# A change to a kernel

A Trainium2 kernel in Tile. Each change is traced through the code before it is run; then its result is given, and at the end why.

## The inputs

From the reference program:

~~~python
D_MODEL = 1024
BATCH = 1
SEQ = 512
DEPTH = 2
N_BRANCHES = 4
BRANCH_WIDTH = 256
HEAD_DIM = 64
N_HEADS = BRANCH_WIDTH // HEAD_DIM
N_IDX_HEADS = 4
IDX_DIM = 32
TOPK_MAX = 256
CONV_WIDTH = 3
CHUNK = 128
N_GROUPS = 4
GROUP_DIM = BRANCH_WIDTH // N_GROUPS
Q_BLOCK = 128
PLE_DIM = 256
ROPE_THETA = 10000.0
EPS = 1e-6
IDX_W_SCALE = (N_IDX_HEADS * IDX_DIM) ** -0.5
IN_SPLITS = (
    BRANCH_WIDTH, BRANCH_WIDTH, BRANCH_WIDTH,
    N_IDX_HEADS * IDX_DIM, IDX_DIM, N_IDX_HEADS,
    BRANCH_WIDTH, BRANCH_WIDTH, BRANCH_WIDTH,
    BRANCH_WIDTH, BRANCH_WIDTH, BRANCH_WIDTH,
    BRANCH_WIDTH, BRANCH_WIDTH,
    N_BRANCHES * BRANCH_WIDTH,
    N_BRANCHES * D_MODEL,
)
IN_COLS = sum(IN_SPLITS)
kernel_name = "hybrid_dsa_conv_stickbreak_gmlp_block"
_first_inputs = setup_inputs
_narrow_inputs = setup_inputs
~~~

The reference program's inputs, by name, type and shape:

~~~text
x: float32 [1, 512, 1024]
p: float32 [2, 1, 512, 256]
positions: int32 [1, 512]
g_pre: float32 [2, 1024]
w_in: float32 [2, 1024, 8100]
conv_w: float32 [2, 3, 256]
conv_b: float32 [2, 256]
ln_g: float32 [2, 256]
ln_b: float32 [2, 256]
w_spatial: float32 [2, 4, 128, 128]
b_spatial: float32 [2, 4, 128]
b_merge: float32 [2, 4096]
w_branch: float32 [2, 4, 256, 1024]
w_out: float32 [2, 1024, 1024]
g_post: float32 [2, 1024]
w_ple: float32 [2, 256, 1024]
w_ple_gate: float32 [2, 1024, 1024]
~~~

## The kernel

This version passes the check below. Parts that the changes do not touch are left out, as marked.

~~~python
import math
from collections import deque
from contextlib import ExitStack
import numpy as np
import concourse.bass as bass
import concourse.tile as tile
from concourse import mybir
from concourse._compat import with_exitstack
from concourse.masks import make_identity
F32 = mybir.dt.float32
F32R = mybir.dt.float32r
I32 = mybir.dt.int32
AF = mybir.ActivationFunctionType
ALU = mybir.AluOpType
L = 2
S = 512
D = 1024
P = 128
NT = S // P
KT = D // P
W = 256
PLE = 256
# ... lines 23 to 26 left out
QK_SCALE = 64 ** -0.5
MASKED = -3.0e38
TAKEN = -3.4028234663852886e38
BETWEEN = -3.2e38
FAR = -1.0e30
OFF = {}
_o = 0
for _n, _w in (("aq", 256), ("ak", 256), ("av", 256), ("iq", 128), ("ik", 32), ("iw", 4),
               ("bb", 256), ("bc", 256), ("bx", 256), ("cq", 256), ("ck", 256), ("cv", 256),
               ("du", 256), ("dv", 256), ("gate", 1024), ("merge", 4096)):
    OFF[_n] = (_o, _w)
    _o += _w
def _span(name, i=0, n=None):
    o, w = OFF[name]
    n = w if n is None else n
    return list(range(o + i, o + i + n))
# ... lines 43 to 132 stand in the diff
        return (pool or psa).tile([P, 512], F32, tag="ps", name=name)
    offs, o = [], 0
    for l in range(L):
        for kind, n, arg in PLAN:
            offs.append((o, n))
            o += P * n
    total = len(offs)
    raws, halves = {}, {}
    state = {"load": 0, "split": 0, "use": 0}
    def load_to(i):
# ... lines 143 to 149 stand in the diff
    def load(dst, src):
        with tc.issue_after(state["last"]):
            nc.sync.dma_start(dst, src)
        return dst
    def split_to(i):
        while state["split"] < min(i, total):
# ... lines 156 to 163 stand in the diff
            halves[k] = (h, lo)
            state["split"] += 1
    def chunk():
        k = state["use"]
        split_to(k + 1 + AHEAD)
        load_to(k + 1 + AHEAD + RAWB)
        state["use"] += 1
        return halves.pop(k)
    def mm3(ps, a, b, start, stop, **kw):
        (ah, al), (bh, bl) = a, b
        nc.tensor.matmul(ps, ah, bh, start=start, stop=False, **kw)
        nc.tensor.matmul(ps, ah, bl, start=False, stop=False, **kw)
        nc.tensor.matmul(ps, al, bh, start=False, stop=stop, **kw)
    def split(h, lo, src, scale=None):
        if scale is None:
            A.copy(h, src)
            V.tensor_tensor(lo, src, h.bitcast(F32), op=ALU.subtract)
# ... lines 181 to 186 stand in the diff
            q = bg[key]
            while c > 0 and q:
                try:
                    next(q[0])
                    c -= 1
                except StopIteration:
                    q.popleft()
    def drain(key):
        tick(**{key: 1 << 30})
# ... lines 196 to 198 left out
        for hf in range(2):
# ... lines 200 to 202 left out
    ident = consts.tile([P, P], F32, name="ident")
# ... lines 204 to 209 left out
    nc.gpsimd.dma_start(freq, bass.AP(tensor=inv_freq.tensor, offset=inv_freq.offset, ap=[[0, P], [1, 48]]))
    cos64 = consts.tile([P, NT, 2, 32], F32, name="cos64")
    sin64 = consts.tile([P, NT, 2, 32], F32, name="sin64")
    cos32 = consts.tile([P, NT, 2, 16], F32, name="cos32")
    sin32 = consts.tile([P, NT, 2, 16], F32, name="sin32")
    tri = consts.tile([P, P], F32R, name="tri")
    ones = consts.tile([P, P], F32R, name="ones")
# ... lines 217 to 223 stand in the diff
        V.tensor_copy(tri, up)
        V.memset(bias0, 0.0)
        G.affine_select(out=bias0, in_=bias0, pattern=[[-1, P]], compare_op=ALU.is_ge, fill=FAR, base=0, channel_multiplier=1)
        posf = sm("posf", NT)
        V.tensor_copy(posf, posi)
        ang = T("ang", (P, NT, 48))
# ... lines 230 to 234 left out
        V.tensor_scalar(turn, turn, big, None, op0=ALU.add)
        V.tensor_scalar(turn, turn, big, None, op0=ALU.subtract)
        c1 = 6.28125
        c2 = float(np.float32(math.floor((2 * math.pi - c1) * 2 ** 21) / 2 ** 21))
        c3 = float(np.float32(2 * math.pi - c1 - c2))
        for c in (c1, c2, c3):
            V.scalar_tensor_tensor(ang, turn, -c, ang, op0=ALU.mult, op1=ALU.add)
# ... lines 242 to 260 stand in the diff
            V.tensor_tensor(v, parts[0], parts[1], op=ALU.add)
            V.tensor_scalar(v, v, 1.0 / n, EPS, op0=ALU.mult, op1=ALU.add)
        else:
            V.tensor_scalar(v, parts[0], 1.0 / n, EPS, op0=ALU.mult, op1=ALU.add)
        G.tensor_tensor(v, v, neg_half, op=ALU.pow)
        return v
# ... lines 267 to 274 stand in the diff
    def norm_in(l, t, xs, gpre):
        ss = sm("ss", 2)
        for hf in range(2):
            j = T("junk")
            A.activation(j, xs[t, hf], AF.Square, accum_out=ss[:, hf:hf + 1])
        r = rstd_of([ss[:, 0:1], ss[:, 1:2]], D, "rs")
        for hf in range(2):
            h = T("h")
            V.scalar_tensor_tensor(h, xs[t, hf], r, gpre[:, hf * 512:(hf + 1) * 512], op0=ALU.mult, op1=ALU.mult)
            ps = bank("htr")
            for b in range(4):
                nc.tensor.transpose(ps[:, b * P:(b + 1) * P], h[:, b * P:(b + 1) * P], ident)
            sl = slice(t * P, (t + 1) * P)
# ... lines 288 to 322 stand in the diff
        norm_in(0, t, xin, gpre)
        if t == 0:
# ... lines 325 to 346 stand in the diff
            d3 = dst.rearrange("p (h f) -> p h f", h=heads)
            s3 = src.rearrange("p (h f) -> p h f", h=heads)
            c3 = cs[:, t].rearrange("p a f -> p (a f)")[:, None, :].to_broadcast([P, heads, 2 * half])
            V.tensor_tensor(d3, s3, c3, op=ALU.mult)
            tmp = T(name)[:, :n].rearrange("p (h f) -> p h f", h=heads)
# ... lines 352 to 355 left out
        def use_t1(t, ps):
            r = T("qkr")
            rope(r, ps, cos64, sin64, 8, t, "ropet")
            tp = bank("qktr")
            for b in range(4):
                nc.tensor.transpose(tp[:, b * P:(b + 1) * P], r[:, b * P:(b + 1) * P], ident)
            pv = tp.rearrange("p (b s) -> p b s", b=4)
# ... lines 363 to 365 left out
            sl = slice(t * P, (t + 1) * P)
            split(kT[0][:, :, sl], kT[1][:, :, sl], pv[:, 2:4])
        def use_t2(t, ps):
# ... lines 369 to 374 left out
            st = T("ist", (P, 5, 3, 32), F32R)
# ... lines 376 to 385 left out
            if t:
                tp = bank("iqtr")
# ... lines 388 to 395 left out
        def select(i):
# ... lines 397 to 400 left out
            cur = T("cur")
# ... lines 402 to 411 left out
            dg = cur[:, i * P:n]
            G.affine_select(out=dg, in_=dg, pattern=[[-1, P]], compare_op=ALU.is_ge, fill=MASKED, base=0, channel_multiplier=1)
            for r in range(ROUNDS):
                m8 = sm("m8", 8)
                V.max(m8, cur[:, :n])
                V.match_replace(cur[:, :n], m8, cur[:, :n], TAKEN)
                yield
            b = T("bias")
            V.tensor_scalar(b[:, :n], cur[:, :n], BETWEEN, FAR, op0=ALU.is_gt, op1=ALU.mult)
# ... lines 421 to 683 stand in the diff
            r = rstd_of([ssq[t][:, 0:1], ssq[t][:, 1:2]], D, "yrs")
            for hf in range(2):
                tmp = T("yt")
                V.scalar_tensor_tensor(tmp, y0[t] if hf == 0 else ps, r, gpost[:, hf * 512:(hf + 1) * 512], op0=ALU.mult, op1=ALU.mult)
                V.tensor_tensor(res[t, hf], res[t, hf], tmp, op=ALU.add)
# ... lines 689 to 697 stand in the diff
        for k in range(2):
            pr = T("praw")
            load(pr, p_t[l, :, k])
            q = (T("ph", dt=F32R), T("pl", dt=F32R))
# ... lines 702 to 708 stand in the diff
                s = slice(t * P, (t + 1) * P)
# ... lines 710 to 739 stand in the diff
    a = {k: np.asarray(v) for k, v in inputs.items()}
    f32 = np.float32
    half = lambda d: (np.float32(10000.0) ** (-np.arange(0, d, 2, dtype=f32) / f32(d))).astype(f32)
    arrays = {
        "w": lay_weights(a["w_in"], a["w_branch"], a["w_out"], a["w_ple"], a["w_ple_gate"]),
        "x": np.ascontiguousarray(a["x"][0]),
        "p_t": np.ascontiguousarray(a["p"][:, 0].transpose(0, 2, 1).reshape(L, 2, P, S).transpose(0, 2, 1, 3)),
        "pos": np.ascontiguousarray(a["positions"][0].reshape(NT, P).T),
        "inv_freq": np.concatenate([half(64), half(32)]),
        "rows": np.concatenate([a["g_pre"], a["g_post"], a["ln_g"], a["ln_b"]], axis=1),
# ... lines 750 to 758 stand in the diff
    aps = [nc.dram_tensor(k, v.shape, mybir.dt.from_np(v.dtype), kind="ExternalInput").ap() for k, v in ins.items()]
    o = nc.dram_tensor("out_0", (S, D), F32, kind="ExternalOutput").ap()
    with tile.TileContext(nc) as tc:
        hybrid_kernel(tc, *aps, o)
    r = run_bass_kernel_spmd(nc, [ins], core_ids=[0])
    return r.results[0]["out_0"].reshape(1, S, D)
~~~

## The check

Each version is built for the chip and then run in the instruction-level simulator with its race detector on. The run must end, and the outputs must be finite and agree with the reference within bounds. A version can fail by a data race, a semaphore race, a deadlock, NaN or inf, wrong values, a read of memory that it has not written, or a refusal by the build. The simulator fills memory that was never written with NaN and refuses most reads of bytes that still belong to an earlier tile. Tile gives a tile its slot at its first write; tiles of one tag take their slots in the order in which the code first writes them, while other ready work may be reordered; a deadlock over slots is found when the kernel is built.

## Change 1, to the kernel above

~~~diff
--- before.py
+++ after.py
@@ -43,90 +43,92 @@
 TGROUPS = {
     "T1": _span("aq") + _span("ak"),
     "T2": _span("av") + _span("iq") + _span("ik") + _span("iw"),
-    "T3": _span("du") + _span("dv"),
-    "T4": _span("gate", 768, 256) + _span("gate", 0, 256),
-    "T5": _span("cv") + _span("gate", 512, 256),
+    "CV": _span("cv"),
+    "DV": _span("dv"),
 }
-CCOLS = [_span("cq", 0, 128), _span("cq", 128, 128), _span("ck", 0, 128), _span("ck", 128, 128)]
-BCOLS = [_span(n, 128 * c, 128) if n != "gate" else _span("gate", 256 + 128 * c, 128)
-         for c in range(2) for n in ("bc", "bx", "bb", "gate")]
-MERGES = (3, 0, 1, 2)
+CCOLS = {(n, c): _span(n, P * c, P) for n in ("cq", "ck", "bb", "bc", "bx", "du") for c in range(2)}
+CCOLS.update({(f"gate{n}", c): _span("gate", W * n + P * c, P) for n in range(4) for c in range(2)})
+MERGES = (3, 1, 2, 0)
+def tiles_of(cols):
+    return 4 if cols <= 256 else 2
 def chunk_plan():
     plan = []
     def tgroup(name, cols):
-        for c in range(4):
-            plan.append(("t", 2 * cols, (name, c)))
-    def merge(n):
-        for dt in range(8):
-            plan.append(("m", KT * P + 2 * P, (n, dt)))
-    for g in ("T1", "T2", "T3", "T4"):
-        tgroup(g, len(TGROUPS[g]))
-    merge(3)
-    for c in range(4):
-        plan.append(("c", KT * P, ("C", c)))
-    tgroup("T5", 512)
-    merge(0)
-    for c in range(8):
-        plan.append(("c", KT * P, ("B", c)))
-    merge(1)
-    merge(2)
+        n = tiles_of(cols)
+        for c in range(KT // n):
+            plan.append(("t", n * cols, (name, c)))
+    def ccols(*names):
+        for a in names:
+            plan.append(("c", KT * P, a))
+    def both(n):
+        return [(n, 0), (n, 1)]
+    tgroup("T1", 512)
+    tgroup("CV", 256)
+    ccols(*both("cq"), *both("ck"))
+    tgroup("T2", 420)
+    for c in range(2):
+        ccols(("bc", c), ("bx", c), ("bb", c))
+    ccols(*both("du"))
+    tgroup("DV", 256)
+    for n in MERGES:
+        ccols(*both(f"gate{n}"))
+    for n in MERGES:
+        for h in range(2):
+            plan.append(("w", 1024, (n, h)))
+            for dt in range(4 * h, 4 * h + 4):
+                plan.append(("c", KT * P, (f"merge{n}", dt)))
     for h in range(2):
         tgroup(f"Y{h}", 512)
     for h in range(2):
-        plan.append(("p", 1024, ("PLE", h)))
-    for h in range(2):
+        plan.append(("p", 1024, h))
         tgroup(f"G{h}", 512)
     return plan
 PLAN = chunk_plan()
 def lay_weights(w_in, w_branch, w_out, w_ple, w_ple_gate):
     parts = []
+    def rows_in(a):
+        return a.reshape(-1, P, a.shape[1]).transpose(1, 0, 2).reshape(P, -1)
     for l in range(L):
         for kind, n, arg in PLAN:
             if kind == "t":
                 g, c = arg
-                rows = slice(256 * c, 256 * c + 256)
-                if g in TGROUPS:
-                    cols = TGROUPS[g]
-                    src = w_in[l][rows][:, cols]
-                elif g[0] == "Y":
-                    h = int(g[1])
-                    src = w_out[l][rows, 512 * h:512 * h + 512]
-                else:
-                    h = int(g[1])
-                    src = w_ple_gate[l][rows, 512 * h:512 * h + 512]
-                a = src.reshape(2, P, -1).transpose(1, 0, 2).reshape(P, -1)
+                h = slice(512 * int(g[1]), 512 * int(g[1]) + 512) if g[0] in "YG" else None
+                src = w_in[l][:, TGROUPS[g]] if h is None else (w_out if g[0] == "Y" else w_ple_gate)[l][:, h]
+                r = P * tiles_of(src.shape[1])
+                a = rows_in(src[r * c:r * c + r])
             elif kind == "c":
-                cols = (CCOLS if arg[0] == "C" else BCOLS)[arg[1]]
-                a = w_in[l][:, cols].reshape(KT, P, P).transpose(1, 0, 2).reshape(P, -1)
-            elif kind == "p":
-                h = arg[1]
-                a = w_ple[l][:, 512 * h:512 * h + 512].reshape(2, P, 512).transpose(1, 0, 2).reshape(P, -1)
+                g, c = arg
+                cols = CCOLS[arg] if arg in CCOLS else _span("merge", D * int(g[5]) + P * c, P)
+                a = rows_in(w_in[l][:, cols])
+            elif kind == "w":
+                a = rows_in(w_branch[l][arg[0]][:, 512 * arg[1]:512 * arg[1] + 512])
             else:
-                b, dt = arg
-                o = OFF["merge"][0] + 1024 * b + P * dt
-                g = w_in[l][:, o:o + P].reshape(KT, P, P).transpose(1, 0, 2).reshape(P, -1)
-                wb = w_branch[l][b][:, P * dt:P * dt + P].reshape(2, P, P).transpose(1, 0, 2).reshape(P, -1)
-                a = np.concatenate([g, wb], axis=1)
+                a = rows_in(w_ple[l][:, 512 * arg:512 * arg + 512])
             assert a.shape == (P, n)
             parts.append(np.ascontiguousarray(a).reshape(-1))
     return np.concatenate(parts)
 @with_exitstack
-def hybrid_kernel(ctx: ExitStack, tc: tile.TileContext, w, x, p_t, pos, inv_freq, rows, small, ws_t, out):
+def hybrid_kernel(ctx: ExitStack, tc: tile.TileContext, w, x, p_t, pos, inv_freq, rows, small, ws_t, b_sp, out):
     nc = tc.nc
     V, A, G = nc.vector, nc.scalar, nc.gpsimd
     consts = ctx.enter_context(tc.tile_pool(name="consts", bufs=1))
-    hpool = ctx.enter_context(tc.tile_pool(name="hpool", bufs=1))
     stream = ctx.enter_context(tc.tile_pool(name="stream", bufs=1))
-    fpool = ctx.enter_context(tc.tile_pool(name="fpool", bufs=FB))
+    qpool = ctx.enter_context(tc.tile_pool(name="qpool", bufs=QB))
     tpool = ctx.enter_context(tc.tile_pool(name="tpool", bufs=TB))
     spool = ctx.enter_context(tc.tile_pool(name="spool", bufs=SB))
-    psm = ctx.enter_context(tc.tile_pool(name="psm", bufs=4, space=bass.MemoryType.PSUM))
-    psa = ctx.enter_context(tc.tile_pool(name="psa", bufs=4, space=bass.MemoryType.PSUM))
+    psm = ctx.enter_context(tc.tile_pool(name="psm", bufs=MB, space=bass.MemoryType.PSUM))
+    psa = ctx.enter_context(tc.tile_pool(name="psa", bufs=8 - MB, space=bass.MemoryType.PSUM))
     dram = ctx.enter_context(tc.tile_pool(name="dram", bufs=1, space=bass.MemoryType.DRAM))
     def T(name, shape=(P, 512), dt=F32):
         return tpool.tile(list(shape), dt, tag="t", name=name)
-    def Fq(name, shape=(P, 2, 512), dt=F32):
-        return fpool.tile(list(shape), dt, tag="f", name=name)
+    def Q(name, dt=F32R):
+        return qpool.tile([P, 4, S], dt, tag="q", name=name)
+    def halves_cm(name):
+        q = Q(name)
+        return q[:, 0:2], q[:, 2:4]
+    def halves_tm(name):
+        q = Q(name).rearrange("p (a k) (b f) -> p a (k b) f", a=2, b=2)
+        return q[:, 0], q[:, 1]
     def sm(name, n, dt=F32):
         return spool.tile([P, n], dt, tag="s", name=name)
     def bank(name, pool=None):
@@ -143,7 +145,7 @@
         while state["load"] < min(i, total):
             k = state["load"]
             o, n = offs[k]
-            r = stream.tile([P, 1280], F32, tag="raw", name=f"raw{k}", bufs=RAWB)
+            r = stream.tile([P, 1024], F32, tag="raw", name=f"raw{k}", bufs=RAWB)
             state["last"] = nc.sync.dma_start(r[:, :n], bass.AP(tensor=w.tensor, offset=w.offset + o, ap=[[n, P], [1, n]])).ins
             raws[k] = r
             state["load"] += 1
@@ -156,8 +158,8 @@
             k = state["split"]
             load_to(k + 1)
             n = offs[k][1]
-            h = stream.tile([P, 1280], F32R, tag="wh", name=f"wh{k}", bufs=WB)
-            lo = stream.tile([P, 1280], F32R, tag="wl", name=f"wl{k}", bufs=WB)
+            h = stream.tile([P, 1024], F32R, tag="wh", name=f"wh{k}", bufs=WB)
+            lo = stream.tile([P, 1024], F32R, tag="wl", name=f"wl{k}", bufs=WB)
             r = raws.pop(k)
             A.copy(h[:, :n], r[:, :n])
             V.tensor_tensor(lo[:, :n], r[:, :n], h[:, :n].bitcast(F32), op=ALU.subtract)
@@ -181,6 +183,14 @@
         else:
             A.mul(h, src, scale)
             V.scalar_tensor_tensor(lo, src, scale, h.bitcast(F32), op0=ALU.mult, op1=ALU.subtract)
+    tables = {"set": None, "prev": None, "last": None}
+    SETS = {AF.Sin: "sin", AF.Exp: "exp", AF.Ln: "exp", AF.Silu: "silu", AF.Tanh: "exp"}
+    def act(out, in_, func, **kw):
+        if tables["last"] is None:
+            tables["last"] = A.activation(out, in_, func, **kw).ins
+            return
+        with tc.issue_after(tables["last"]):
+            tables["last"] = A.activation(out, in_, func, **kw).ins
     bg = {"a": deque(), "b": deque()}
     def tick(**n):
         for key, c in n.items():
@@ -217,7 +227,7 @@
     bias0 = consts.tile([P, P], F32, name="bias0")
     def make_consts():
         one = T("one")[:, :P]
-        V.memset(one, 1.0)
+        V.memset(one, -1.0)
         V.tensor_copy(ones, one)
         up = T("up")[:, :P]
         G.affine_select(out=up, in_=one, pattern=[[-1, P]], compare_op=ALU.is_ge, fill=0.0, base=0, channel_multiplier=1)
@@ -242,19 +252,20 @@
         lim = 3.1415925
         V.tensor_scalar(ang, ang, lim, -lim, op0=ALU.min, op1=ALU.max)
         sn = T("sn", (P, NT, 48))
-        A.activation(sn, ang, AF.Sin)
+        act(sn, ang, AF.Sin)
         V.tensor_scalar(turn, ang, -1.0, None, op0=ALU.mult)
         V.tensor_tensor(ang, ang, turn, op=ALU.max)
         V.tensor_scalar(ang, ang, -1.0, float(np.float32(math.pi / 2)), op0=ALU.mult, op1=ALU.add)
         cs = T("cs", (P, NT, 48))
-        A.activation(cs, ang, AF.Sin)
+        act(cs, ang, AF.Sin)
         for ct, st, s in ((cos64, sin64, slice(0, 32)), (cos32, sin32, slice(32, 48))):
             for hf in range(2):
                 V.tensor_copy(ct[:, :, hf], cs[:, :, s])
             V.tensor_scalar(st[:, :, 0], sn[:, :, s], -1.0, None, op0=ALU.mult)
             V.tensor_copy(st[:, :, 1], sn[:, :, s])
-    def row(l, o, n, name, pool_tile):
-        return load(pool_tile, bass.AP(tensor=rows.tensor, offset=rows.offset + l * 2560 + o, ap=[[0, P], [1, n]]))
+    def row(l, o, name):
+        t = spool.tile([P, D], F32, tag="row", name=name, bufs=2)
+        return load(t, bass.AP(tensor=rows.tensor, offset=rows.offset + l * 2560 + o, ap=[[0, P], [1, D]]))
     def rstd_of(parts, n, name):
         v = sm(name, 1)
         if len(parts) > 1:
@@ -267,8 +278,7 @@
     hT = {}
     def new_hT(l):
         for q in range(2):
-            hT[q] = (hpool.tile([P, 4, S], F32R, tag=f"hh{q}", name=f"hh{l}_{q}"),
-                     hpool.tile([P, 4, S], F32R, tag=f"hl{q}", name=f"hl{l}_{q}"))
+            hT[q] = (Q(f"hh{q}"), Q(f"hl{q}"))
     def hk(kt, s=slice(0, S)):
         h, lo = hT[kt // 4]
         return h[:, kt % 4, s], lo[:, kt % 4, s]
@@ -288,35 +298,28 @@
             pv = ps.rearrange("p (b s) -> p b s", b=4)
             split(hT[hf][0][:, :, sl], hT[hf][1][:, :, sl], pv)
     def tgroup(lhs, cols, use, ticks):
-        cs = [chunk() for _ in range(4)]
+        n = tiles_of(cols)
+        cs = [chunk() for _ in range(KT // n)]
         for t in range(NT):
             ps = bank("tg", psm)
             for kt in range(KT):
-                h, lo = cs[kt // 2]
-                k = kt % 2
-                mm3(ps[:, :cols], lhs(kt, t), (h[:, k * cols:(k + 1) * cols], lo[:, k * cols:(k + 1) * cols]), kt == 0, kt == KT - 1)
+                h, lo = cs[kt // n]
+                s = slice(kt % n * cols, kt % n * cols + cols)
+                mm3(ps[:, :cols], lhs(kt, t), (h[:, s], lo[:, s]), kt == 0, kt == KT - 1)
             use(t, ps)
             tick(**ticks)
     def ccol(use, ticks):
         h, lo = chunk()
         ps = bank("cc", psm)
         for kt in range(KT):
-            mm3(ps, (h[:, kt * P:(kt + 1) * P], lo[:, kt * P:(kt + 1) * P]), hk(kt), kt == 0, kt == KT - 1)
+            s = slice(kt * P, (kt + 1) * P)
+            mm3(ps, (h[:, s], lo[:, s]), hk(kt), kt == 0, kt == KT - 1)
         use(ps)
         tick(**ticks)
     def hlhs(kt, t):
         return hk(kt, slice(t * P, (t + 1) * P))
-    def back_transpose(o_view, oT, s0, nt, name):
-        ps = bank(name)
-        pv = ps.rearrange("p (c t s) -> p c t s", c=2, t=2)
-        for t in range(nt):
-            for c in range(2):
-                nc.tensor.transpose(pv[:, c, t, :], o_view[:, t, c * P:(c + 1) * P], ident)
-        n = nt * P
-        src = ps.rearrange("p (c s) -> p c s", c=2)[:, :, :n]
-        split(oT[0][:, :, s0:s0 + n], oT[1][:, :, s0:s0 + n], src)
     xdram = dram.tile([S, D], F32, name="xdram")
-    gpre = row(0, 0, D, "gpre", Fq("gpre0", (P, D)))
+    gpre = row(0, 0, "gpre")
     split_to(1)
     new_hT(0)
     for t in range(NT):
@@ -325,22 +328,18 @@
             make_consts()
     xin = None
     for l in range(L):
-        prm = spool.tile([P, 44], F32, tag="prm", name="prm", bufs=2)
+        prm = spool.tile([P, 40], F32, tag="prm", name="prm", bufs=2)
         load(prm, small[l])
         conv_w = lambda c, i: prm[:, 3 * c + i:3 * c + i + 1]
         conv_b = lambda c: prm[:, 6 + c:7 + c]
         b_merge = lambda n, dt: prm[:, 8 + 8 * n + dt:9 + 8 * n + dt]
-        b_sp = lambda g: prm[:, 40 + g:41 + g]
-        lnp = T("lnp", (P, 512))
-        row(l, 2048, 512, "ln", lnp)
-        ws = T("ws", (P, 4, P))
-        load(ws, ws_t[l])
-        kT = (Fq("kTh", dt=F32R), Fq("kTl", dt=F32R))
-        va = (Fq("vah", (P, NT, W), F32R), Fq("val", (P, NT, W), F32R))
+        V.tensor_scalar(prm[:, 8:40], prm[:, 8:40], 0.5, None, op0=ALU.mult)
+        kT = halves_cm("kT")
+        va = halves_tm("va")
         ikT = T("ikT", dt=F32R)
-        gates = {n: Fq(f"gate{n}", (P, NT, W)) for n in (3, 0)}
+        gates = {}
         qT, iqT, iws, bias, qkr = {}, {}, {}, {}, {}
-        oT = {}
+        oT, raw = {}, {}
         def rope(dst, src, cs, sn, heads, t, name):
             half = cs.shape[-1]
             n = heads * 2 * half
@@ -421,263 +420,258 @@
             bias[i] = b
         def attend(i):
             n = (i + 1) * P
+            sl = slice(i * P, n)
             av = bank("av")
-            sums = sm("sums", 4)
-            for h in range(4):
-                b0, c = 64 * (h % 2), h // 2
-                rs = slice(b0, b0 + 64)
-                ps = bank("lg")
-                mm3(ps[:, :n], (qT[i][rs, 0, c], qT[i][rs, 1, c]), (kT[0][rs, c, :n], kT[1][rs, c, :n]), True, True)
-                pr = T("pr")
-                mx = sm("mx", 1)
-                V.tensor_tensor_reduce(out=pr[:, :n], in0=ps[:, :n], in1=bias[i][:, :n], scale=1.0, scalar=TAKEN,
-                                       op0=ALU.add, op1=ALU.max, accum_out=mx)
-                V.tensor_scalar(mx, mx, -1.0, None, op0=ALU.mult)
-                A.activation(pr[:, :n], pr[:, :n], AF.Exp, bias=mx, accum_out=sums[:, h:h + 1])
-                yield
-                tp = bank("ptr")
-                for j in range(i + 1):
-                    nc.tensor.transpose(tp[:, j * P:(j + 1) * P], pr[:, j * P:(j + 1) * P], ident)
-                pt = (T("pth", dt=F32R), T("ptl", dt=F32R))
-                split(pt[0][:, :n], pt[1][:, :n], tp[:, :n])
-                hs = slice(h * 64, h * 64 + 64)
-                for j in range(i + 1):
-                    js = slice(j * P, (j + 1) * P)
-                    mm3(av[:, hs], (pt[0][:, js], pt[1][:, js]), (va[0][:, j, hs], va[1][:, j, hs]), j == 0, j == i)
-                yield
-            inv = sm("inv", 4)
-            V.reciprocal(inv, sums)
-            o = T("oa")[:, :W]
-            V.tensor_tensor(o.rearrange("p (h f) -> p h f", h=4), av[:, :W].rearrange("p (h f) -> p h f", h=4),
-                            inv[:, :, None].to_broadcast([P, 4, 64]), op=ALU.mult)
-            V.tensor_tensor(o, o, gates[0][:, i], op=ALU.mult)
+            for c in range(2):
+                prs = []
+                for b in range(2):
+                    rs = slice(64 * b, 64 * b + 64)
+                    ps = bank("lg")
+                    mm3(ps[:, :n], (qT[i][rs, 0, c], qT[i][rs, 1, c]), (kT[0][rs, c, :n], kT[1][rs, c, :n]), True, True)
+                    pr = T("pr")
+                    mx, total = sm("mx", 1), sm("total", 1)
+                    V.tensor_tensor_reduce(out=pr[:, :n], in0=ps[:, :n], in1=bias[i][:, :n], scale=1.0, scalar=TAKEN,
+                                           op0=ALU.add, op1=ALU.max, accum_out=mx)
+                    V.tensor_scalar(mx, mx, -1.0, None, op0=ALU.mult)
+                    act(pr[:, :n], pr[:, :n], AF.Exp, bias=mx, accum_out=total)
+                    V.reciprocal(total, total)
+                    V.tensor_scalar(pr[:, :n], pr[:, :n], total, None, op0=ALU.mult)
+                    prs.append(pr)
+                    yield
+                for j0 in range(0, i + 1, 2):
+                    js = range(j0, min(j0 + 2, i + 1))
+                    tp = bank("ptr")
+                    for j in js:
+                        for b in range(2):
+                            o = (2 * (j - j0) + b) * P
+                            nc.tensor.transpose(tp[:, o:o + P], prs[b][:, j * P:(j + 1) * P], ident)
+                    w = 2 * P * len(js)
+                    pt = (T("pth", dt=F32R), T("ptl", dt=F32R))
+                    split(pt[0][:, :w], pt[1][:, :w], tp[:, :w])
+                    for j in js:
+                        o = slice(2 * (j - j0) * P, 2 * (j - j0 + 1) * P)
+                        cs = slice(c * P, (c + 1) * P)
+                        mm3(av[:, c * 256:(c + 1) * 256], (va[0][:, j, cs], va[1][:, j, cs]), (pt[0][:, o], pt[1][:, o]), j == 0, j == i)
+                    yield
+            o = T("oa")[:, :W].rearrange("p (c s) -> p c s", c=2)
+            for c in range(2):
+                for b in range(2):
+                    rs = slice(64 * b, 64 * b + 64)
+                    s = (2 * c + b) * P
+                    V.tensor_tensor(o[rs, c], av[rs, s:s + P], gates[c][rs, sl], op=ALU.mult)
             if 0 not in oT:
-                oT[0] = (Fq("oTah", dt=F32R), Fq("oTal", dt=F32R))
-            back_transpose(o[:, None, :], oT[0], i * P, 1, "oatr")
+                oT[0] = halves_cm("oTa")
+            split(oT[0][0][:, :, sl], oT[0][1][:, :, sl], o)
             yield
-        tgroup(hlhs, 512, use_t1, {})
-        tgroup(hlhs, 420, use_t2, {})
         def run_select():
             for i in range(NT):
                 yield from select(i)
         def run_attend():
+            while 1 not in gates:
+                yield
             for i in range(NT):
-                while i not in bias:
-                    yield
                 yield from attend(i)
-        bg["a"].append(run_select())
-        du = Fq("du", (P, NT, W))
-        vn = (Fq("vnh", (P, NT, W), F32R), Fq("vnl", (P, NT, W), F32R))
-        wsT = (T("wsh", (P, 4, P), F32R), T("wsl", (P, 4, P), F32R))
-        G.affine_select(out=ws, in_=ws, pattern=[[0, 4], [1, P]], compare_op=ALU.is_ge, fill=0.0, base=0, channel_multiplier=-1)
-        split(wsT[0], wsT[1], ws)
-        def use_t3(t, ps):
-            A.copy(du[:, t], ps[:, 0:W])
-            st = sm("bst", 6)
-            V.bn_stats(st, ps[:, W:2 * W])
-            mv = sm("bag", 2)
-            V.bn_aggr(mv, st)
-            r = rstd_of([mv[:, 1:2]], 1, "lnr")
-            vf = T("vf")[:, :W]
-            V.tensor_scalar(vf, ps[:, W:2 * W], mv[:, 0:1], r, op0=ALU.subtract, op1=ALU.mult)
-            V.tensor_tensor(vf, vf, lnp[:, 0:W], op=ALU.mult)
-            V.tensor_tensor(vf, vf, lnp[:, W:2 * W], op=ALU.add)
-            split(vn[0][:, t], vn[1][:, t], vf)
-        tgroup(hlhs, 512, use_t3, {"a": 3})
-        oT[3] = (Fq("oTdh", dt=F32R), Fq("oTdl", dt=F32R))
-        def mix(hf):
-            ps = bank("mix")
-            ts = slice(2 * hf, 2 * hf + 2)
-            for g in range(4):
-                gs = slice(64 * g, 64 * g + 64)
-                mm3(ps[:, g * P:(g + 1) * P], (wsT[0][:, g], wsT[1][:, g]), (vn[0][:, ts, gs], vn[1][:, ts, gs]), True, True)
-            o = T("od", (P, 2, W))
-            for g in range(4):
-                gs = slice(64 * g, 64 * g + 64)
-                V.scalar_tensor_tensor(o[:, :, gs], ps[:, g * P:(g + 1) * P].rearrange("p (t f) -> p t f", t=2), b_sp(g),
-                                       du[:, ts, gs], op0=ALU.add, op1=ALU.mult)
-            V.tensor_tensor(o, o, gates[3][:, ts], op=ALU.mult)
-            back_transpose(o, oT[3], 256 * hf, 2, "odtr")
-        def use_t4(t, ps):
-            A.activation(gates[3][:, t], ps[:, 0:W], AF.Silu)
-            A.activation(gates[0][:, t], ps[:, W:2 * W], AF.Silu)
-            if t % 2:
-                mix(t // 2)
-        tgroup(hlhs, 512, use_t4, {"a": 3})
-        bg["b"].append(run_attend())
-        m = {}
-        mT = {}
-        def merge(n, ticks):
-            first, last = n == MERGES[0], n == MERGES[-1]
-            late = None
-            def finish(dt, h, lo, g):
-                ps = bank("z", psm)
-                o = KT * P
-                for k in range(2):
-                    s = slice(o + k * P, o + (k + 1) * P)
-                    mm3(ps, (h[:, s], lo[:, s]), (oT[n][0][:, k], oT[n][1][:, k]), k == 0, k == 1)
-                if first:
-                    m[dt] = T(f"m{dt}")
-                    V.tensor_tensor(m[dt], ps, g, op=ALU.mult)
-                else:
-                    V.tensor_tensor(g, ps, g, op=ALU.mult)
-                    V.tensor_tensor(m[dt], m[dt], g, op=ALU.add)
-                if last:
-                    if dt % 2 == 0:
-                        mT[dt // 2] = (Fq(f"mh{dt}", dt=F32R), Fq(f"ml{dt}", dt=F32R))
-                    split(mT[dt // 2][0][:, dt % 2], mT[dt // 2][1][:, dt % 2], m[dt])
-            for dt in range(8):
-                h, lo = chunk()
-                ps = bank("mg", psm)
-                for kt in range(KT):
-                    mm3(ps, (h[:, kt * P:(kt + 1) * P], lo[:, kt * P:(kt + 1) * P]), hk(kt), kt == 0, kt == KT - 1)
-                g = T("g")
-                A.activation(g, ps, AF.Sigmoid, bias=b_merge(n, dt))
-                if late:
-                    finish(*late)
-                late = (dt, h, lo, g)
-                tick(**ticks)
-            finish(*late)
-        merge(3, {"a": 4, "b": 3})
-        oT.pop(3)
-        cq = (Fq("cqh", dt=F32R), Fq("cql", dt=F32R))
-        ck = (Fq("ckh", dt=F32R), Fq("ckl", dt=F32R))
-        for c in range(4):
-            dst, sc = ((cq, QK_SCALE), (ck, None))[c // 2]
-            ccol(lambda ps: split(dst[0][:, c % 2], dst[1][:, c % 2], ps, sc), {"a": 4, "b": 3})
-        vc = (Fq("vch", (P, NT, W), F32R), Fq("vcl", (P, NT, W), F32R))
-        gates[2] = Fq("gate2", (P, NT, W))
-        def use_t5(t, ps):
-            split(vc[0][:, t], vc[1][:, t], ps[:, 0:W])
-            A.activation(gates[2][:, t], ps[:, W:2 * W], AF.Silu)
-        tgroup(hlhs, 512, use_t5, {"a": 4, "b": 3})
-        drain("a")
-        drain("b")
+        def pair(name):
+            return T(name + "h", dt=F32R), T(name + "l", dt=F32R)
+        tgroup(hlhs, 512, use_t1, {})
+        vc = halves_tm("vc")
+        tgroup(hlhs, 256, lambda t, ps: split(vc[0][:, t], vc[1][:, t], ps[:, :W]), {})
+        cq = halves_cm("cq")
+        ck = halves_cm("ck")
+        for dst, sc in ((cq, QK_SCALE), (ck, None)):
+            for c in range(2):
+                ccol(lambda ps: split(dst[0][:, c], dst[1][:, c], ps, sc), {})
         UNITS = ([(0, 0)], [(1, 0)], [(2, 0), (3, 256)])
         WIDTH = (512, 384, 384)
+        where = {j: (u, c0) for u, bl in enumerate(UNITS) for j, c0 in bl}
+        def diagonal(x, u):
+            for j, c0 in UNITS[u]:
+                dg = x[:, c0:c0 + P]
+                G.affine_select(out=dg, in_=dg, pattern=[[1, P]], compare_op=ALU.is_gt, fill=0.0, base=0, channel_multiplier=-1)
         def stick():
-            oc = Fq("oc", (P, NT, W))
-            where = {j: (u, c0) for u, bl in enumerate(UNITS) for j, c0 in bl}
-            for h in range(4):
-                rs = slice(64 * (h % 2), 64 * (h % 2) + 64)
-                c = h // 2
-                z, sp, sh = {}, {}, {}
-                for u in (2, 1, 0):
-                    ps = bank("cz")
-                    for j, c0 in UNITS[u]:
-                        nn = S - j * P
-                        ks = slice(j * P, (j + 1) * P)
-                        mm3(ps[:, c0:c0 + nn], (ck[0][rs, c, ks], ck[1][rs, c, ks]),
-                            (cq[0][rs, c, j * P:], cq[1][rs, c, j * P:]), True, True)
-                    n = WIDTH[u]
-                    z[u], sp[u] = T("cz"), T("csp")
-                    A.copy(z[u][:, :n], ps[:, :n])
-                    A.activation(sp[u][:, :n], ps[:, :n], AF.Abs)
+            with tc.issue_after(tables["last"]):
+                tables["last"] = A.preload_act_table_set("natural_log_exp_and_others").ins
+            for c in range(2):
+                oc = T("oc")
+                for b in range(2):
+                    rs = slice(64 * b, 64 * b + 64)
+                    z, sh = {}, {}
+                    for u in (2, 1, 0):
+                        n = WIDTH[u]
+                        ps = bank("cz")
+                        for j, c0 in UNITS[u]:
+                            ks = slice(j * P, (j + 1) * P)
+                            mm3(ps[:, c0:c0 + S - j * P], (ck[0][rs, c, ks], ck[1][rs, c, ks]),
+                                (cq[0][rs, c, j * P:], cq[1][rs, c, j * P:]), True, True)
+                        z[u], sp = T("cz"), T("csp")
+                        A.copy(z[u][:, :n], ps[:, :n])
+                        A.activation(sp[:, :n], ps[:, :n], AF.Abs)
+                        act(sp[:, :n], sp[:, :n], AF.Exp, scale=-1.0)
+                        act(sp[:, :n], sp[:, :n], AF.Ln, bias=1.0)
+                        V.scalar_tensor_tensor(sp[:, :n], z[u][:, :n], 0.0, sp[:, :n], op0=ALU.max, op1=ALU.add)
+                        diagonal(sp, u)
+                        sh[u] = pair("sp")
+                        split(sh[u][0][:, :n], sh[u][1][:, :n], sp[:, :n])
+                        yield
+                    av = bank("cav")
+                    cs = slice(c * P, (c + 1) * P)
+                    for u in range(3):
+                        n = WIDTH[u]
+                        ps = bank("cs")
+                        for j, c0 in UNITS[u]:
+                            nn = S - j * P
+                            for i in range(j, NT):
+                                ui, ci = where[i]
+                                off = (i - j) * P
+                                ni = S - i * P
+                                for q in range(2):
+                                    nc.tensor.matmul(ps[:, c0 + off:c0 + nn], tri if i == j else ones,
+                                                     sh[ui][q][:, ci:ci + ni], start=(i == j and q == 0), stop=(i == NT - 1 and q == 1))
+                        w = z[u]
+                        V.tensor_tensor(w[:, :n], w[:, :n], ps[:, :n], op=ALU.add)
+                        act(w[:, :n], w[:, :n], AF.Exp)
+                        diagonal(w, u)
+                        wh, wl = pair("cw")
+                        split(wh[:, :n], wl[:, :n], w[:, :n])
+                        for j, c0 in UNITS[u]:
+                            s = slice(c0, c0 + S - j * P)
+                            mm3(av[:, j * P:], (vc[0][:, j, cs], vc[1][:, j, cs]), (wh[:, s], wl[:, s]), j == 0, j == NT - 1)
+                        yield
+                    A.copy(oc[rs], av[rs])
                     yield
-                for u in (2, 1, 0):
-                    n = WIDTH[u]
-                    A.activation(sp[u][:, :n], sp[u][:, :n], AF.Exp, scale=-1.0)
-                for u in (2, 1, 0):
-                    n = WIDTH[u]
-                    A.activation(sp[u][:, :n], sp[u][:, :n], AF.Ln, bias=1.0)
-                    V.scalar_tensor_tensor(sp[u][:, :n], z[u][:, :n], 0.0, sp[u][:, :n], op0=ALU.max, op1=ALU.add)
-                    for j, c0 in UNITS[u]:
-                        dg = sp[u][:, c0:c0 + P]
-                        G.affine_select(out=dg, in_=dg, pattern=[[1, P]], compare_op=ALU.is_gt, fill=0.0, base=0, channel_multiplier=-1)
-                    sh[u] = (T("sph", dt=F32R), T("spl", dt=F32R))
-                    split(sh[u][0][:, :n], sh[u][1][:, :n], sp[u][:, :n])
-                    yield
-                for u in (2, 1, 0):
-                    n = WIDTH[u]
-                    ps = bank("cs")
-                    for j, c0 in UNITS[u]:
-                        nn = S - j * P
-                        for i in range(j, NT):
-                            ui, ci = where[i]
-                            off = (i - j) * P
-                            ni = S - i * P
-                            for q in range(2):
-                                nc.tensor.matmul(ps[:, c0 + off:c0 + nn], tri if i == j else ones,
-                                                 sh[ui][q][:, ci:ci + ni], start=(i == j and q == 0), stop=(i == NT - 1 and q == 1))
-                    V.tensor_tensor(z[u][:, :n], z[u][:, :n], ps[:, :n], op=ALU.subtract)
-                    for j, c0 in UNITS[u]:
-                        dg = z[u][:, c0:c0 + P]
-                        G.affine_select(out=dg, in_=dg, pattern=[[1, P]], compare_op=ALU.is_gt, fill=FAR, base=0, channel_multiplier=-1)
-                    yield
-                wt = {}
-                for u in (2, 1, 0):
-                    n = WIDTH[u]
-                    A.activation(z[u][:, :n], z[u][:, :n], AF.Exp)
-                    wt[u] = (T("cwh", dt=F32R), T("cwl", dt=F32R))
-                    split(wt[u][0][:, :n], wt[u][1][:, :n], z[u][:, :n])
-                    yield
-                av = bank("cav")
-                hs = slice(64 * h, 64 * h + 64)
-                for i in range(NT):
-                    for j in range(i + 1):
-                        u, c0 = where[j]
-                        s = slice(c0 + (i - j) * P, c0 + (i - j + 1) * P)
-                        mm3(av[:, i * 64:(i + 1) * 64], (wt[u][0][:, s], wt[u][1][:, s]), (vc[0][:, j, hs], vc[1][:, j, hs]), j == 0, j == i)
-                V.tensor_tensor(oc[:, :, hs], av[:, :W].rearrange("p (t f) -> p t f", t=NT), gates[2][:, :, hs], op=ALU.mult)
-                yield
-            oT[2] = (Fq("oTch", dt=F32R), Fq("oTcl", dt=F32R))
-            for hf in range(2):
-                back_transpose(oc[:, 2 * hf:2 * hf + 2], oT[2], 256 * hf, 2, "octr")
-                yield
-        bg["a"].append(stick())
-        merge(0, {"a": 4})
-        oT.pop(0)
-        oT[1] = (Fq("oTbh", dt=F32R), Fq("oTbl", dt=F32R))
+                raw[2, c] = oc
+        bg["b"].append(stick())
+        tgroup(hlhs, 420, use_t2, {"b": 3})
+        bg["a"].append(run_select())
+        bg["a"].append(run_attend())
         cur = {}
         def use_bc(ps):
             cur["c"] = T("bc")
             A.copy(cur["c"], ps)
         def use_bx(ps):
-            y = Fq("by", (P, S + 2))
-            V.memset(y[:, 0:2], 0.0)
-            V.tensor_tensor(y[:, 2:], ps, cur["c"], op=ALU.mult)
-            c = cur["n"]
+            y, t = cur["c"], T("bt")
+            V.tensor_tensor(y, ps, y, op=ALU.mult)
+            V.tensor_scalar(t, y, conv_w(c, 2), None, op0=ALU.mult)
+            for i in (1, 0):
+                d = 2 - i
+                V.scalar_tensor_tensor(t[:, d:], y[:, :S - d], conv_w(c, i), t[:, d:], op0=ALU.mult, op1=ALU.add)
+            cur["c"] = t
+        def use_bb(ps):
             t = cur["c"]
-            V.tensor_scalar(t, y[:, 0:S], conv_w(c, 0), None, op0=ALU.mult)
-            V.scalar_tensor_tensor(t, y[:, 1:S + 1], conv_w(c, 1), t, op0=ALU.mult, op1=ALU.add)
-            V.scalar_tensor_tensor(t, y[:, 2:S + 2], conv_w(c, 2), t, op0=ALU.mult, op1=ALU.add)
-        def use_bb(ps):
-            V.scalar_tensor_tensor(cur["c"], cur["c"], conv_b(cur["n"]), ps, op0=ALU.add, op1=ALU.mult)
-        def use_bg(ps):
-            g = T("bg")
-            A.activation(g, ps, AF.Silu)
-            V.tensor_tensor(g, g, cur["c"], op=ALU.mult)
-            c = cur["n"]
-            split(oT[1][0][:, c], oT[1][1][:, c], g)
+            V.scalar_tensor_tensor(t, t, conv_b(c), ps, op0=ALU.add, op1=ALU.mult)
+            raw[1, c] = t
         for c in range(2):
-            cur["n"] = c
-            for f in (use_bc, use_bx, use_bb, use_bg):
-                ccol(f, {"a": 4})
-        merge(1, {"a": 4})
-        drain("a")
-        oT.pop(1)
+            for f in (use_bc, use_bx, use_bb):
+                ccol(f, {"a": 4, "b": 3})
+        du = [T(f"du{c}") for c in range(2)]
+        for c in range(2):
+            ccol(lambda ps: A.copy(du[c], ps), {"a": 4, "b": 3})
+        lnp = load(T("lnp"), bass.AP(tensor=rows.tensor, offset=rows.offset + l * 2560 + 2048, ap=[[0, P], [1, 512]]))
+        ws = load(T("ws", (P, 4, P)), ws_t[l])
+        bsp = T("bsp")[:, :W].rearrange("p (c s) -> p c s", c=2)
+        for c in range(2):
+            load(bsp[:, c], bass.AP(tensor=b_sp.tensor, offset=b_sp.offset + (4 * l + 2 * c) * P, ap=[[P, 2], [0, 64], [1, P]]))
+        G.affine_select(out=ws, in_=ws, pattern=[[0, 4], [1, P]], compare_op=ALU.is_ge, fill=0.0, base=0, channel_multiplier=-1)
+        wsT = (T("wsh", (P, 4, P), F32R), T("wsl", (P, 4, P), F32R))
+        split(wsT[0], wsT[1], ws)
+        vn = halves_tm("vn")
+        def use_dv(t, ps):
+            st = sm("bst", 6)
+            V.bn_stats(st, ps[:, :W])
+            mv = sm("bag", 2)
+            V.bn_aggr(mv, st)
+            r = rstd_of([mv[:, 1:2]], 1, "lnr")
+            vf = T("vf")[:, :W]
+            V.tensor_scalar(vf, ps[:, :W], mv[:, 0:1], r, op0=ALU.subtract, op1=ALU.mult)
+            V.tensor_tensor(vf, vf, lnp[:, 0:W], op=ALU.mult)
+            V.tensor_tensor(vf, vf, lnp[:, W:2 * W], op=ALU.add)
+            split(vn[0][:, t], vn[1][:, t], vf)
+        tgroup(hlhs, 256, use_dv, {"a": 4, "b": 3})
+        for c in range(2):
+            cs = slice(c * P, (c + 1) * P)
+            o = T("od")
+            for t0 in (0, 2):
+                ps = bank("mix")
+                for t in range(2):
+                    mm3(ps[:, t * 256:(t + 1) * 256], (vn[0][:, t0 + t, cs], vn[1][:, t0 + t, cs]),
+                        (wsT[0][:, 2 * c:2 * c + 2], wsT[1][:, 2 * c:2 * c + 2]), True, True)
+                for b in range(2):
+                    rs = slice(64 * b, 64 * b + 64)
+                    V.tensor_tensor(o[rs, t0 * P:(t0 + 2) * P].rearrange("p (t s) -> p t s", t=2),
+                                    ps[rs].rearrange("p (t b s) -> p t b s", t=2, b=2)[:, :, b],
+                                    bsp[rs, c][:, None, :].to_broadcast([64, 2, P]), op=ALU.add)
+            V.tensor_tensor(o, o, du[c], op=ALU.mult)
+            raw[3, c] = o
+        drain("b")
+        for n in MERGES:
+            for c in range(2):
+                g = T(f"gate{n}{c}")
+                ccol(lambda ps: act(g, ps, AF.Silu), {"a": 4, "b": 4})
+                if n == 0:
+                    gates[c] = g
+                else:
+                    V.tensor_tensor(g, g, raw.pop((n, c)), op=ALU.mult)
+                    oT[n, c] = pair("oT")
+                    split(*oT[n, c], g)
+        m = {}
+        mT = {}
+        def oTk(n, k):
+            return (oT[0][0][:, k], oT[0][1][:, k]) if n == 0 else oT[n, k]
+        def merge(n, ticks):
+            first, last = n == MERGES[0], n == MERGES[-1]
+            late = None
+            def finish(dt, wb, g):
+                ps = bank("z", psm)
+                for k in range(2):
+                    s = slice(k * 512 + dt % 4 * P, k * 512 + dt % 4 * P + P)
+                    mm3(ps, (wb[0][:, s], wb[1][:, s]), oTk(n, k), k == 0, k == 1)
+                if first:
+                    m[dt] = T(f"m{dt}")
+                    V.scalar_tensor_tensor(m[dt], g, 1.0, ps, op0=ALU.add, op1=ALU.mult)
+                else:
+                    V.scalar_tensor_tensor(g, g, 1.0, ps, op0=ALU.add, op1=ALU.mult)
+                    V.tensor_tensor(m[dt], m[dt], g, op=ALU.add)
+                if last:
+                    if dt % 4 == 0:
+                        mT[dt // 4] = (Q("mh"), Q("ml"))
+                    split(mT[dt // 4][0][:, dt % 4], mT[dt // 4][1][:, dt % 4], m[dt], 0.5)
+            for dt in range(8):
+                if dt % 4 == 0:
+                    wb = chunk()
+                h, lo = chunk()
+                ps = bank("mg", psm)
+                for kt in range(KT):
+                    s = slice(kt * P, (kt + 1) * P)
+                    mm3(ps, (h[:, s], lo[:, s]), hk(kt), kt == 0, kt == KT - 1)
+                g = T("g")
+                act(g, ps, AF.Tanh, bias=b_merge(n, dt), scale=0.5)
+                if late:
+                    finish(*late)
+                late = (dt, wb, g)
+                tick(**ticks)
+            finish(*late)
+        for n in MERGES:
+            if n == 0:
+                drain("a")
+            merge(n, {"a": 3})
         res = {}
         for t in range(NT):
             for hf in range(2):
                 res[t, hf] = T(f"res{t}{hf}")
                 src = x if l == 0 else xdram
                 load(res[t, hf], src[t * P:(t + 1) * P, hf * 512:(hf + 1) * 512])
-        merge(2, {})
-        oT.pop(2)
-        gpost = row(l, 1024, D, "gpost", Fq("gpost", (P, D)))
+        gpost = row(l, 1024, "gpost")
         y0, ssq = {}, {}
         def mlhs(kt, t):
             s = slice(t * P, (t + 1) * P)
-            return mT[kt // 2][0][:, kt % 2, s], mT[kt // 2][1][:, kt % 2, s]
+            return mT[kt // 4][0][:, kt % 4, s], mT[kt // 4][1][:, kt % 4, s]
         def use_y0(t, ps):
-            if t % 2 == 0:
-                pair = Fq(f"y{t}")
-                y0[t], y0[t + 1] = pair[:, 0], pair[:, 1]
+            y0[t] = T("y0")
             A.copy(y0[t], ps)
             ssq[t] = sm("ssq", 2)
             j = T("junk")
             A.activation(j, y0[t], AF.Square, accum_out=ssq[t][:, 0:1])
-        xT = {}
+        xT = {hf: (Q(f"xh{hf}"), Q(f"xl{hf}")) for hf in range(2)}
         def use_y1(t, ps):
             j = T("junk")
             A.activation(j, ps, AF.Square, accum_out=ssq[t][:, 1:2])
@@ -689,9 +683,8 @@
                 tp = bank("xtr")
                 for b in range(4):
                     nc.tensor.transpose(tp[:, b * P:(b + 1) * P], res[t, hf][:, b * P:(b + 1) * P], ident)
-                q = (T("xh", (P, 4, P), F32R), T("xl", (P, 4, P), F32R))
-                split(q[0], q[1], tp.rearrange("p (b s) -> p b s", b=4))
-                xT[t, hf] = q
+                s = slice(t * P, (t + 1) * P)
+                split(xT[hf][0][:, :, s], xT[hf][1][:, :, s], tp.rearrange("p (b s) -> p b s", b=4))
         tgroup(mlhs, 512, use_y0, {})
         tgroup(mlhs, 512, use_y1, {})
         pts = []
@@ -702,7 +695,7 @@
             split(q[0], q[1], pr)
             pts.append(q)
         ple = {}
-        for hf in range(2):
+        def project(hf):
             h, lo = chunk()
             for t in range(NT):
                 ps = bank("ple", psm)
@@ -710,30 +703,30 @@
                 for k in range(2):
                     cs = slice(512 * k, 512 * k + 512)
                     mm3(ps, (pts[k][0][:, s], pts[k][1][:, s]), (h[:, cs], lo[:, cs]), k == 0, k == 1)
-                if hf == 0:
-                    pair = Fq(f"ple{t}")
-                    ple[t, 0], ple[t, 1] = pair[:, 0], pair[:, 1]
-                A.copy(ple[t, hf], ps)
+                ple[t, hf] = T("ple")
+                A.mul(ple[t, hf], ps, 0.5)
         def xlhs(kt, t):
-            h, lo = xT[t, kt // 4]
-            return h[:, kt % 4], lo[:, kt % 4]
+            h, lo = xT[kt // 4]
+            s = slice(t * P, (t + 1) * P)
+            return h[:, kt % 4, s], lo[:, kt % 4, s]
         if l + 1 < L:
-            gpre = row(l + 1, 0, D, "gpre", Fq("gpre", (P, D)))
+            gpre = row(l + 1, 0, "gpre")
             new_hT(l + 1)
         def gate(hf):
             def use(t, ps):
                 g = T("pg")
-                A.activation(g, ps, AF.Sigmoid)
-                V.tensor_tensor(g, g, ple[t, hf], op=ALU.mult)
+                act(g, ps, AF.Tanh, scale=0.5)
+                V.scalar_tensor_tensor(g, g, 1.0, ple[t, hf], op0=ALU.add, op1=ALU.mult)
                 V.tensor_tensor(res[t, hf], res[t, hf], g, op=ALU.add)
                 dst = out if l + 1 == L else xdram
                 nc.sync.dma_start(dst[t * P:(t + 1) * P, hf * 512:(hf + 1) * 512], res[t, hf])
                 if hf and l + 1 < L:
                     norm_in(l + 1, t, res, gpre)
             return use
-        tgroup(xlhs, 512, gate(0), {})
-        tgroup(xlhs, 512, gate(1), {})
-FB, TB, SB, RAWB, WB, AHEAD = 15, 33, 24, 2, 3, 1
+        for hf in range(2):
+            project(hf)
+            tgroup(xlhs, 512, gate(hf), {})
+QB, TB, SB, RAWB, WB, AHEAD, MB = 10, 30, 24, 2, 5, 1, 4
 def kernel(**inputs):
     import concourse.bacc as bacc
     from concourse.bass_utils import run_bass_kernel_spmd
@@ -750,9 +743,9 @@
         "small": np.ascontiguousarray(np.concatenate([
             a["conv_w"].reshape(L, 3, 2, P).transpose(0, 3, 2, 1).reshape(L, P, 6),
             a["conv_b"].reshape(L, 2, P).transpose(0, 2, 1),
-            a["b_merge"].reshape(L, 32, P).transpose(0, 2, 1),
-            a["b_spatial"].transpose(0, 2, 1)], axis=2)),
+            a["b_merge"].reshape(L, 32, P).transpose(0, 2, 1)], axis=2)),
         "ws_t": np.ascontiguousarray(a["w_spatial"].transpose(0, 3, 1, 2)),
+        "b_sp": a["b_spatial"],
     }
     nc = bacc.Bacc("TRN2", target_bir_lowering=False, num_devices=1)
     ins = {f"in_{k}": v for k, v in arrays.items()}
~~~

### Trace

1. Hunks in order.
 - TGROUPS, CCOLS, MERGES, `chunk_plan`, `lay_weights`: new chunk order, at most 1024 columns, kind "c" now for merge too, new kind "w".
 - Pools: `fpool` and `hpool` become `qpool` (tag "q", [P,4,S]); psm has MB=4 banks and psa 4; new argument `b_sp`.
 - Stream tiles shrink from 1280 to 1024 columns.
 - `act()`: chained through `issue_after`.
 - `one` becomes -1.0, which alters `tri` and `ones`.
 - `row`: tag "row", two buffers.
 - `tgroup`: new chunk counts; `ccol` only names its slice; `back_transpose` goes.
 - `prm`: 40 columns, 8:40 halved.
 - `attend`, `stick`, conv, mix, gates, `merge`: channel-major outputs.
 - Tail: xT in "q", `project` interleaved, Tanh for Sigmoid.
 - Constants: QB 10, TB 30, WB 5.

2. Does the plan order equal the use order? Plan: T1 (4 chunks of 2*512), CV (2 of 4*256), cq, ck, T2 (4 of 840), bc/bx/bb twice, du, DV, eight gates, then per branch and half one "w" and four merge columns, then Y0, Y1, p, G0, p, G1. The body calls the same sequence; `project(hf)` takes the "p" chunk and `tgroup` the G. "w" holds [P, 2*512], read at `k * 512 + dt % 4 * P`. For "merge3", `int(g[5])` is 3. Orders agree.

3. Stream slots. `tgroup` takes four chunks, and `split_to(k + 1 + AHEAD)` on the fourth asks for a fifth: 5 tiles, WB=5. In `merge` at dt=4: the old wb (for `late`), the new wb, h4 and the split-ahead tile make 4. The previous group's last reads are earlier in code, so the slots come free.

4. SBUF bytes per partition: q 10*8192=81920; t 30*2048=61440; raw 2*4096=8192; wh+wl 10*4096=40960; row 8192; s about 768; prm about 320; visible consts about 5300. The sum is about 207100, against about 208 KiB. Only some const declarations are left out; about 5.8 KB remains.

5. Tag "q". Layer start: hT 4, kT, va, vc, cq, ck = 9, and `vn` makes 10. That fits even if stick were still live. At the last merge: hT 4, oTa 1, mT 4 = 9. Later mT 4 + xT 4, then xT 4 + new hT 4. No deadlock here.

6. Is stick finished in time for tag "t"? It yields 7 times per head, 28 in all. T2 gives 4*3=12, and the six conv columns give 18, so 30 cover it before du. Its own peak is z 3, four split halves, sp and a new pair = 10, plus oc (slot at its first write, `A.copy(oc[rs], av[rs])`). With qT 4, ikT, iq tiles, bias, the select score tile and two or three conv tiles, the estimate stays below 30. The exact index tiles stand in omitted lines.

7. Tag "t" in merge(3), with attend ticking 3 per column. Base: oT 12, gates 2, qT 4, bias at most 3 = 21. Attend yields 7, 7, 9, 9. At dt=0: 21 + g + prs 2 + pt 2 = 26. At dt=4, four m and one g with qT0, qT1 and bias1 gone: 23, plus 4 = 27. At dt=7 before the tick: qT 1, bias 1, gates 2, oT 12, m 7, g 1 = 24, with prs 2 and pt 2 = 28. This pt is the last block of i=2, whose transposes precede its write, so prs may already be free. 30 is not exceeded. Afterwards the four oT[3] tiles leave. This fits.

8. Can attend begin without its inputs? `while 1 not in gates: yield` holds it; `gates[c] = g` comes last as MERGES ends with 0. The queue runs select first, so bias exists. `drain("a")` stands before merge(0), hence oT[0] is written before `oTk(0, k)`.

9. PSUM groups. In attend, `av[:, c*256:...]` starts at j==0; c=1's start clears the bank's bits, but c=0 is complete and its data stay, as the Trainium skill's PSUM page says that only bits are cleared. In stick, `av[:, j * P:]` starts at j=0 over 512 columns, and j=1..3 add onto columns whose bits are set. Columns 0:128 never see stop=True; that page states `last_mm` has no observable effect. In "cs" unit 2, j=3's start follows the end of j=2's group. In mix, t=1's start follows t=0's three products. Sums hold.

10. Signs in stick. `one` is -1, so `tri` and `ones` are -1, and `w + ps` equals the former subtraction. Diagonal: the former fill FAR before Exp becomes fill 0 after Exp; equal unless Exp overflows for masked entries. There z is an ordinary scaled logit, so overflow is unlikely. The loop variable `w` in `stick` and `attend` is local and does not disturb `w.tensor` in `load_to`.

11. Attend layout: rhs columns are (b, s), the output rows both heads' channels. `av[rs, s:s + P]` with s=(2c+b)*P picks head 2c+b's rows and columns. One PSUM input and one SBUF input: legal. The probabilities are normalised before the product.

12. Sigmoid as tanh: sigmoid(x) = 0.5(1 + tanh(x/2)). `prm[:, 8:40]` is halved, `scale=0.5`, and the final split carries 0.5; `A.mul(ple, ps, 0.5)` does it for the PLE gate. Values agree.

13. Conv: `t[:, d:]` adds y[:, :S-d] with tap 1 at d=1 and tap 0 at d=2; zero padding is implied. Mix: out[f,(g,i)] sums vn[j,f]*ws[j,g,i], and row block b reads group 2c+b. Both are right.

14. The b_sp load: source `[[P, 2], [0, 64], [1, P]]`, destination `bsp[:, c]` of [128, 128]. Would differing dims be refused? Both name 16384 elements in the same order, row 64b+f getting group 2c+b. The Trainium skill's DMA page warns of an SBUF side whose later dims step partitions; the destination as written steps partitions in dim 0 only. Whether the builder demands equal dims is not printed, so this remains a residual risk.

15. `A.preload_act_table_set(...)` is a new call; its legality is not shown. `tables["last"]` is set by the Sin calls in `make_consts` before stick starts. The `act` chain follows code order, the same order in which slots are first written, so it adds no cycle as long as the slots suffice in that order.

16. Row tiles: gpre, gpost, the next gpre; the third takes gpre's slot after its last norm. xdram reads and writes go through a Tile DRAM tile, which orders them.

17. Weighing: no certain fault is found. The riskiest places are the b_sp load with unequal dims, the preload call and the "t" count that comes near 30. The riskiest new access for values is attend's diagonal read of `av`, closed by `s = (2 * c + b) * P` with `rs`. The forecast is a pass, with a build refusal or slot deadlock as the main alternatives.

Verdict before the run: it passes the check (chance of passing: 70 in 100).

### Result

The version passed the check.

## Why change 1 passed

A near version read memory that it had not written, or went out of bounds:

~~~text
RuntimeError: Attempt to read data for sbuf tensor vc_605 (id: 108) accessed memory that's uninitialized
~~~

From that version to this one:

~~~diff
--- before.py
+++ after.py
@@ -64,6 +64,6 @@
         return [(n, 0), (n, 1)]
     tgroup("T1", 512)
+    tgroup("CV", 256)
     ccols(*both("cq"), *both("ck"))
-    tgroup("CV", 256)
     tgroup("T2", 420)
     for c in range(2):
@@ -475,4 +475,6 @@
             return T(name + "h", dt=F32R), T(name + "l", dt=F32R)
         tgroup(hlhs, 512, use_t1, {})
+        vc = halves_tm("vc")
+        tgroup(hlhs, 256, lambda t, ps: split(vc[0][:, t], vc[1][:, t], ps[:, :W]), {})
         cq = halves_cm("cq")
         ck = halves_cm("ck")
@@ -480,5 +482,4 @@
             for c in range(2):
                 ccol(lambda ps: split(dst[0][:, c], dst[1][:, c], ps, sc), {})
-        vc = halves_tm("vc")
         UNITS = ([(0, 0)], [(1, 0)], [(2, 0), (3, 256)])
         WIDTH = (512, 384, 384)
@@ -541,5 +542,4 @@
                 raw[2, c] = oc
         bg["b"].append(stick())
-        tgroup(hlhs, 256, lambda t, ps: split(vc[0][:, t], vc[1][:, t], ps[:, :W]), {"b": 2})
         tgroup(hlhs, 420, use_t2, {"b": 3})
         bg["a"].append(run_select())
~~~

The version holds because `vc` is complete before any step of `stick` can be issued. `tgroup(hlhs, 256, lambda t, ps: split(vc[0][:, t], vc[1][:, t], ps[:, :W]), {})` writes all four blocks with no ticks, and `bg["b"].append(stick())` comes later. `tgroup("CV", 256)` moves in the plan to match.

In the near version that group ran after the append, with `{"b": 2}`. `use(t, ps)` writes block t, then `tick(**ticks)` advances `stick` by two steps. Steps 1 to 3 are the score units. Step 4, after t=1, reads block 0. Step 5, after t=2, reads block 1. Step 6, in the same tick, is the unit `(2, 0), (3, 256)`: `mm3(av[:, j * P:], (vc[0][:, j, cs], ...` reads blocks 2 and 3. Block 3 is written only at t=3, so the read precedes its writer in code order and has no earlier write to wait for.

The message names only `vc_605` and uninitialised memory; that the piece is block 3 follows from the code count, since blocks 0 to 2 are each written before they are read. The deciding rule comes from the code: a generator step issues its reads at the tick that runs it. With `vc` full beforehand, `{"b": 3}` during T2 is safe.

The trace in hindsight. The forecast was right. The recounts agree: 28 `stick` yields against 12 + 18 ticks, attend yields of 7, 7, 9, 9, five split tiles, and tag "q" reaching 10.

The trace missed the place where the near version broke. Step 2 matches the chunk order and step 6 asks whether `stick` ends in time; neither asks whether `vc` is full when `stick` first reads it.

Step 6 rested on omitted index tiles, step 7 on slots "may already be free", step 10 on "overflow is unlikely". The pass settles, for build and simulator, step 14's unequal load dims, step 15's preload call and that the 30 slots of tag "t" suffice, though not the exact counts. On a chip these are not run.

To carry over. When a background generator is advanced by ticks inside the loop that writes its operand, count its steps to the first read of each block and check that the block's write comes earlier in code, above all where one unit reads two blocks.
